# A change to a kernel

A Trainium2 kernel in raw Bass. Each change is traced through the code before it is run; then its result is given, and at the end why.

## The inputs

From the reference program:

~~~python
D_MODEL = 1024
BATCH = 1
SEQ = 512
DEPTH = 2
N_CONV_LAYERS = DEPTH // 2
N_ATTN_LAYERS = DEPTH - N_CONV_LAYERS
CONV_WIDTH = 31
WINDOW_DILATIONS = ((128, 1), (512, 4), (2048, 16))
N_GROUPS = len(WINDOW_DILATIONS)
HEADS_PER_GROUP = 8
HEAD_DIM = 128
GROUP_WIDTH = HEADS_PER_GROUP * HEAD_DIM
Q_WIDTH = N_GROUPS * GROUP_WIDTH
ATTN_OUT_WIDTH = HEADS_PER_GROUP * HEAD_DIM
ATTN_BLOCK = 128
ROPE_THETA = 500000.0
ROT_DIM = HEAD_DIM // 4
NEG_INF = -1e30
N_EXPERTS = 64
TOP_K = 8
EXPERT_DIM = 256
SHARED_DIM = 256
ROUTED_SCALE = 2.5
MOE_ROWS = 128
DEEPNORM_ALPHA = (2.0 * DEPTH) ** 0.25
DEEPNORM_BETA = (8.0 * DEPTH) ** -0.25
LN_EPS = 1e-5
kernel_name = "yoco_conformer_dilated_attn_moe"
_drawn_inputs = setup_inputs
def setup_inputs(seed: int = 0) -> dict:
    key = jax.random.key(seed)
    ks = iter(jax.random.split(key, 32))
    f32 = jnp.float32
    def nrm(shape, scale):
        return jax.random.normal(next(ks), shape, f32) * scale
    D = D_MODEL
    nA, nB = N_CONV_LAYERS, N_ATTN_LAYERS
    return {
        "x": nrm((BATCH, SEQ, D), 1.0),
        "positions": jnp.broadcast_to(jnp.arange(SEQ, dtype=jnp.int32), (BATCH, SEQ)),
        "ln1_g": 1.0 + nrm((DEPTH, D), 0.02),
        "ln1_b": nrm((DEPTH, D), 0.02),
        "ln2_g": 1.0 + nrm((DEPTH, D), 0.02),
        "ln2_b": nrm((DEPTH, D), 0.02),
        "conv_w_in": nrm((nA, D, 2 * D), D ** -0.5),
        "conv_b_in": nrm((nA, 2 * D), 0.02),
        "conv_w_dw": nrm((nA, CONV_WIDTH, D), CONV_WIDTH ** -0.5),
        "conv_b_dw": nrm((nA, D), 0.02),
        "conv_ln_g": 1.0 + nrm((nA, D), 0.02),
        "conv_ln_b": nrm((nA, D), 0.02),
        "conv_w_out": nrm((nA, D, D), D ** -0.5 * DEEPNORM_BETA),
        "conv_b_out": nrm((nA, D), 0.02),
        "w_kv": nrm((D, 2 * Q_WIDTH), D ** -0.5),
        "attn_w_q": nrm((nB, D, Q_WIDTH), D ** -0.5),
        "attn_w_o": nrm((nB, ATTN_OUT_WIDTH, D), ATTN_OUT_WIDTH ** -0.5 * DEEPNORM_BETA),
        "router_w": nrm((DEPTH, D, N_EXPERTS), D ** -0.5),
        "router_bias": nrm((DEPTH, N_EXPERTS), 0.01),
        "exp_w_gate": nrm((DEPTH, N_EXPERTS, D, EXPERT_DIM), D ** -0.5),
        "exp_w_up": nrm((DEPTH, N_EXPERTS, D, EXPERT_DIM), D ** -0.5),
        "exp_w_down": nrm((DEPTH, N_EXPERTS, EXPERT_DIM, D), EXPERT_DIM ** -0.5 * DEEPNORM_BETA),
        "sh_w_gate": nrm((DEPTH, D, SHARED_DIM), D ** -0.5),
        "sh_w_up": nrm((DEPTH, D, SHARED_DIM), D ** -0.5),
        "sh_w_down": nrm((DEPTH, SHARED_DIM, D), SHARED_DIM ** -0.5 * DEEPNORM_BETA),
    }
def setup_inputs(seed=0):
    import zlib
    import numpy as np
    out = dict(_drawn_inputs(seed))
    spreads = {}
    factors = {'conv_ln_b': 2.699, 'conv_b_in': 2.946, 'conv_ln_g': 2.91}
    for name, (base, spread) in spreads.items():
        noise = np.random.default_rng([zlib.crc32(name.encode()), seed]).standard_normal(out[name].shape)
        drawn = base * np.exp(spread * noise) if base else spread * noise
        out[name] = __import__('jax').numpy.asarray(drawn.astype(out[name].dtype))
    for name, factor in factors.items():
        out[name] = (out[name] * factor).astype(out[name].dtype)
    return out
~~~

## The kernel

This version passes the check below. Parts that the changes do not touch are left out, as marked.

~~~python
from contextlib import ExitStack
import numpy as np
import concourse.bass as bass
from concourse import mybir
F32 = mybir.dt.float32
I32 = mybir.dt.int32
U32 = mybir.dt.uint32
F32R = mybir.dt.float32r
ALU = mybir.AluOpType
ACT = mybir.ActivationFunctionType
AXX = mybir.AxisListType.X
P = 128
D = 1024
KT = D // P
T = 512
NT = T // P
# ... lines 17 to 19 left out
QW = 3 * D
# ... lines 21 to 24 left out
NB = E + OVER
CH = 2048
SLOTS = 6
PIECES = 3
ALPHA = float(4.0 ** 0.25)
EPS = 1e-5
NEG = -1e30
QSCALE = float(128 ** -0.5)
ROUTED_SCALE = 2.5
MAGIC = 12582912.0
TWO_PI = (6.28125, 0.0019350051879882812, 3.0198280420415554e-07)
PI_LO = 3.1415925
def build(nc, x, positions, ln1_g, ln1_b, ln2_g, ln2_b, conv_w_in, conv_b_in, conv_w_dw, conv_b_dw,
# ... lines 38 to 44 stand in the diff
    with ctx:
        def sb(name, shape, dt=F32):
            return ctx.enter_context(nc.sbuf_tensor(name, shape, dt))
        def sem(name):
            return ctx.enter_context(nc.semaphore(name))
        ident = sb("ident", [P, P])
        before = sb("before", [P, P])
        ones = sb("ones", [P, P])
        inv_d = sb("inv_d", [P, P])
# ... lines 54 to 57 left out
        imod = sb("imod", [P, P], I32)
        RW = sb("RW", [P, 2, KT, E])
        RB = sb("RB", [P, 2, E])
        LNG = sb("LNG", [P, D])
        LNB = sb("LNB", [P, D])
        cosT = sb("cosT", [32, T])
        sinT = sb("sinT", [32, T])
# ... lines 65 to 67 left out
        IDX = sb("IDX", [P, NB], U32)
        GTAB = sb("GTAB", [P, NB])
        IDXG = sb("IDXG", [P, 2], U32)
        IDXS = sb("IDXS", [P, 2], U32)
        base1 = sb("base1", [P, E])
        over_c = sb("over_c", [P, E])
        erow = sb("erow", [1, NB], I32)
# ... lines 75 to 83 left out
        extra = sb("extra", [1, 1], I32)
        etmp = sb("etmp", [32, 2], I32)
# ... lines 86 to 88 left out
        s8i = sb("s8i", [P, NT * 8], I32)
        b8i = sb("b8i", [P, NT * 8], I32)
        p8i = sb("p8i", [P, NT * 8], I32)
# ... lines 92 to 108 left out
        X, XT, BIG, W = lay_out([("X", [NT, D], F32),
                                 ("XT", [KT, T], F32),
                                 ("BIG", [23552], F32),
                                 ("W", [SLOTS, CH], F32)])
        WL0, WL1, WH, XL, _, XH = lay_out([("WL0", [2, CH], F32R), ("WL1", [2, CH], F32R), ("WH", [2, 2, CH], F32R),
                                           ("XL", [2, D], F32R), ("to_XH", [15616 - 10240], F32), ("XH", [2, D], F32R)])
        WL = (WL0, WL1)
        _, XTH, _, RAW, PH, PL, XTL = lay_out([("to_XTH", [NT, D], F32), ("XTH", [KT, T], F32R), ("to_RAW", [23552], F32),
                                               ("RAW", [PIECES, D], F32), ("PH", [PIECES, D], F32R),
                                               ("PL", [PIECES, D], F32R), ("XTL", [KT, T], F32R)])
        sb("all_layouts", [P, 2 * NT * D + 23552 + 3 * PIECES * D + KT * T])
        def big(at, *shape):
            n = int(np.prod(shape))
            ap = BIG[:, at:at + n]
            if len(shape) == 2:
                return ap.rearrange("p (a b) -> p a b", a=shape[0])
            if len(shape) == 3:
                return ap.rearrange("p (a b c) -> p a b c", a=shape[0], b=shape[1])
            return ap
        HALO = TAPS - 1
        HP = big(0, KT, HALO + T)
        Y = big(4352, KT, T)
        SG = big(8448, 2, T)
        SQ = big(9472, 2, T)
        RS = big(10496, T)
        DWR = BIG[0:TAPS, 11008:11008 + D]
        ROT = BIG[0:32, 16384:16384 + 4 * T].rearrange("p (a b) -> p a b", a=4)
        POSI = BIG[0:32, 18432:18432 + T]
        BOUT = big(15360, D)
        TP = big(18944, 4, T)
        Y2 = big(20992, 4, T)
        V = BIG[:, 0:12288].rearrange("p (g n c) -> p g n c", g=3, n=NT)
        O0 = big(12288, NT, D)
        O12 = big(0, NT, D)
        QT = big(16384, 2, 2, T)
        KTT = big(18432, 2, 2, T)
        PR = big(20480, NT, 256)
        PRT = big(21504, 8, P)
        RT = BIG[0:32, 22528:22528 + 2 * T].rearrange("p (a b) -> p a b", a=2)
        OT = big(4096, HEADS, T)
        SC, BI, BR, MK, GS, GT, SLM = (big(256 * i, NT, E) for i in range(7))
        EQ = BIG[:, 2048:4096].rearrange("p (n j e) -> p n j e", n=NT, j=8)
        EG = BIG[:, 4096:6144].rearrange("p (n j e) -> p n j e", n=NT, j=8)
        SLs = big(7424, 2, F)
        UPs = big(7936, 2, F)
        HSs = big(8448, 2, F)
        HTs = big(8960, 2, F)
# ... lines 156 to 161 stand in the diff
        SLm = big(19712, 2, F)
        Hm = big(20224, 2, F)
        HTm = big(20736, 2, F)
        s_vec, s_posd, s_zero = sem("vec_loaded"), sem("pos_loaded"), sem("zeros_stored")
        s_xin = [sem(f"x_loaded{n}") for n in range(NT)]
        s_rw = sem("router_loaded")
        s_gb = sem("ln_vectors_loaded")
        s_w = [sem(f"chunk{i}_loaded") for i in range(SLOTS)]
        s_cst = sem("constants_ready")
# ... lines 171 to 178 left out
        s_mu, s_yc, s_sq, s_vm = sem("mean_ready"), sem("centred"), sem("squared"), sem("variance_steps")
        s_std, s_t, s_z = sem("conv_std"), sem("conv_normed"), sem("conv_silu")
        s_mix = [sem(f"mix{i}_product") for i in range(2)]
        s_res = sem("residual_added")
        s_nvar, s_nstd, s_norm = sem("norm_variance"), sem("norm_std"), sem("norm_out")
        s_xr = [sem(f"xrows_stored{i}") for i in range(2)]
        s_rt = sem("router_logits")
        s_sc = sem("router_scores")
        s_mk = sem("router_mask")
# ... lines 188 to 195 stand in the diff
        s_ssl = [sem(f"shared_silu{i}") for i in range(2)]
        s_sh = [sem(f"shared_hidden{i}") for i in range(2)]
        s_sht = [sem(f"shared_hidden_T{i}") for i in range(2)]
        s_she = [sem(f"shared_hidden_T_copied{i}") for i in range(2)]
        s_sy = [sem(f"shared_product{i}") for i in range(2)]
        s_sye = [sem(f"shared_out{i}") for i in range(2)]
        s_ax = [sem("acc_low_tile"), sem("acc_high_tile")]
        s_acc = [[sem(f"acc_stored{i}_{k}") for k in range(2)] for i in range(2)]
        s_xg0 = [sem(f"gather_cleared{i}") for i in range(2)]
        s_mw = [[sem(f"expert_w{i}_{k}") for k in range(SLOTS)] for i in range(2)]
        s_ga = [[sem(f"gathered{i}_{k}") for k in range(2)] for i in range(2)]
        s_tx = [sem(f"gather_transposed{i}") for i in range(2)]
        s_xh = [sem(f"rows_high{i}") for i in range(2)]
        s_xl = [sem(f"rows_low{i}") for i in range(2)]
        s_wh = [sem(f"weights_high{i}") for i in range(2)]
        s_wl = [sem(f"weights_low{i}") for i in range(2)]
        s_gu = [sem(f"gate_up{i}") for i in range(2)]
        s_sl = [sem(f"expert_silu{i}") for i in range(2)]
        s_hd = [sem(f"expert_hidden{i}") for i in range(2)]
        s_ht = [sem(f"hidden_transposed{i}") for i in range(2)]
        s_he = [sem(f"hidden_T_copied{i}") for i in range(2)]
# ... lines 217 to 223 stand in the diff
        s_s, s_m, s_p = sem("scores_ready"), sem("row_max_ready"), sem("probs_ready")
        s_pt, s_pte = sem("probs_transposed"), sem("probs_T_copied")
        s_o, s_oe = sem("pv_product"), sem("pv_copied")
        s_st0, s_st1 = sem("stats_out"), sem("stats_in")
        s_ic = [sem(f"indices_copied{i}") for i in range(2)]
        s_go = sem("indirect_dmas_released")
        s_veh = sem("v_copied_odd")
        s_dve_w = sem("mix_exponents")
        s_wexp, s_wts = sem("mix_exp"), sem("mix_weighted")
# ... lines 233 to 255 left out
        for i, (key, src, k, freed) in enumerate(order):
            if i == n_first:
                freed_first = list(owner)
                for g in range(3):
                    for hf in range(2):
                        at = QW + g * D + hf * 512
                        pieces += [w_kv[2 * P * q:2 * P * (q + 1), at:at + 512].rearrange("(k p) n -> p k n", p=P)
                                   for q in range(4)]
                for h, g in [(h, 0) for h in range(HEADS)] + [(h, g) for h in range(HEADS) for g in (1, 2)]:
                    at = g * D + h * P
# ... lines 266 to 292 left out
        def _(sp):
# ... lines 294 to 298 left out
            def ln_vectors(r):
# ... lines 300 to 302 left out
                sp.dma_start(LNG[:, :], g[r // 2:r // 2 + 1, :].broadcast_to([P, D])).then_inc(s_gb, 16)
                sp.dma_start(LNB[:, :], b[r // 2:r // 2 + 1, :].broadcast_to([P, D])).then_inc(s_gb, 16)
            def store_xrows(l):
                for n in range(NT):
                    sp.wait_ge(s_norm, 2 * NT * l + n + 1)
                    sp.dma_start(xrows[n * P:(n + 1) * P, :], X[:, n, :]).then_inc(s_xr[l], 16)
            def moe(l):
                freed = freed_first if l == 0 else freed_last
                def load(slot, e):
                    s, c = slot // 3, slot % 3
                    if c < 2:
                        src = (exp_w_gate, exp_w_up)[c][l, bass.ds(e, 1)].rearrange("e (p k) n -> p (e k) n", p=P)
                        dst = W[:, slot, :].rearrange("p (k n) -> p k n", k=KT)
                    else:
                        src = exp_w_down[l, bass.ds(e, 1)].rearrange("e (k p) n -> p (e k) n", p=P)
                        dst = W[:, slot, :].rearrange("p (k n) -> p k n", k=2)
                    sp.dma_start(dst, src).then_inc(s_mw[l][slot], 16)
                def store_acc(n):
                    sp.wait_ge(s_ax[n // 2], 2 * l + n % 2 + 1)
                    sp.dma_start(acc[n * P:(n + 1) * P, :], AXB[:, n % 2, :]).then_inc(s_acc[l][n % 2], 16)
# ... lines 323 to 337 left out
                n = sp.value_load(extra[0:1, 0:1], min_val=0, max_val=OVER // 2) + E // 2
                def load_gate_up(b, s):
                    e = sp.value_load(erow[0:1, bass.ds(b, 1)], min_val=0, max_val=E - 1)
# ... lines 341 to 343 left out
                def load_down(b, s):
                    e = sp.value_load(erow[0:1, bass.ds(b, 1)], min_val=0, max_val=E - 1)
                    sp.wait_ge(s_yd[l], b - 1)
                    load(3 * s + 2, e)
                load_gate_up(2, 0)
                with sp.Fori(0, n - 2) as it:
                    load_gate_up(it * 2 + 3, 1)
                    load_down(it * 2 + 2, 0)
                    load_gate_up(it * 2 + 4, 0)
                    load_down(it * 2 + 3, 1)
# ... lines 354 to 363 stand in the diff
                sp.dma_start(vec_rows[at:at + k, :], v.rearrange("a (k p) -> (a k) p", p=P)).then_inc(s_vec, 16)
            sp.dma_start(DWR, conv_w_dw[0]).then_inc(s_vec, 16)
            for n in range(NT):
                sp.dma_start(X[:, n, :], x[0, n * P:(n + 1) * P, :]).then_inc(s_xin[n], 16)
            load_chunk(0)
            load_chunk(1)
            sp.dma_start(POSI.bitcast(I32), positions.broadcast_to([32, T])).then_inc(s_posd, 16)
            sp.dma_start(invf[:, :], inv_freq).then_inc(s_posd, 16)
            for i in range(2, 6):
                load_chunk(i)
            sp.dma_start(BOUT, conv_b_out.broadcast_to([P, D])).then_inc(s_gb, 16)
            ln_vectors(0)
            for l in range(2):
# ... lines 377 to 383 stand in the diff
            ln_vectors(1)
            n0 = moe(0)
            sp.wait_ge(s_yd[0], n0 * 2)
            for j, src in enumerate(pieces):
                if j == PIECES:
                    ln_vectors(2)
                if j >= PIECES:
                    sp.wait_ge(s_pl, j - PIECES + 1)
                sp.dma_start(RAW[:, j % PIECES, :].rearrange("p (k n) -> p k n", k=src.shape[1]), src).then_inc(piece_at[j][0], 16)
# ... lines 393 to 399 left out
            sp.dma_start(statP[:, 0, :, :], stat_ex[0].rearrange("(i j) c -> i j c", j=NT)).then_inc(s_st1, 16)
            sp.dma_start(statN[:, 1, :, :], stat_ex[1].rearrange("(n p) c -> p n c", p=P)).then_inc(s_st1, 16)
            for i in range(n_first + SLOTS, len(plan)):
                load_chunk(i)
            store_xrows(1)
            ln_vectors(3)
            moe(1)
            for n in range(NT):
# ... lines 408 to 414 stand in the diff
            def link(ins):
                chain[0] += 1
                ins.then_inc(s_pool, 1)
                pool.wait_ge(s_pool, chain[0])
            pool.memset(XG[:, 0, :], 0.0)
            pool.memset(ones[:, :], 1.0)
            pool.memset(inv_d[:, :], 1.0 / D)
            pool.memset(eps[:, :], EPS)
# ... lines 423 to 430 left out
            pool.iota(pcol[:, 1:2], [[0, 1]], base=T + 1, channel_multiplier=1, allow_small_or_imprecise_dtypes=True)
# ... lines 432 to 452 left out
                pool.affine_select(out=mask_far[:, h * P:(h + 1) * P], in_=mask_far[:, h * P:(h + 1) * P],
                                   compare_op=ALU.is_ge, fill=NEG, base=0, pattern=[[-1, P]],
                                   channel_multiplier=1).then_inc(s_cst, 1)
            for j in range(KT):
                for w in range(1, POOL_TAPS):
                    i = j * POOL_TAPS + w
                    pool.wait_ge(s_tp, i + 1)
                    pool.tensor_tensor(Y[:, j, :], Y[:, j, :], TP[:, i % 4, :], ALU.add).then_inc(s_yp, 1)
# ... lines 461 to 467 stand in the diff
                    if n >= 2:
                        pool.wait_ge(s_sht[l], n - 1)
                    pool.tensor_tensor(HSs[:, n % 2, :], SLs[:, n % 2, :], UPs[:, n % 2, :], ALU.mult).then_inc(s_sh[l], 1)
                    if n in (1, 2):
                        mix_in(l, n - 1)
# ... lines 473 to 540 stand in the diff
                pool.tensor_tensor(AXB[:, n % 2, :], AXB[:, n % 2, :], YS[:, n % 2, :], ALU.add).then_inc(s_ax[0], 1)
            moe(0)
            moe(1)
        @block.scalar
        def _(act):
            A = nc.scalar.activation
            def xt_low(q):
                n = q % NT
                act.wait_ge(s_xps, q + 1)
# ... lines 550 to 564 left out
            def moe(l):
# ... lines 566 to 587 left out
                n = act.value_load(extra[0:1, 0:1], min_val=0, max_val=OVER // 2) + E // 2
                act.wait_ge(s_ax[1], 2 * l + 2)
                act.wait_ge(s_xr[l], 16 * NT)
                def rows_high(b, s):
                    act.wait_ge(s_tx[l], b + 1)
                    A(XH[:, s, :], PS[:, 0:2, :].rearrange("p a t -> p (a t)"), ACT.Copy).then_inc(s_xh[l], 1)
                def weights_high(b, s, it):
                    for c in range(2):
                        act.wait_ge(s_mw[l][3 * s + c], it * 16 + 16)
                        A(WH[:, s, c, :], W[:, 3 * s + c, :], ACT.Copy).then_inc(s_wh[l], 1)
# ... lines 598 to 607 stand in the diff
                        weights_high(b + 2, s, it + 1)
                    if more or s == 0:
# ... lines 610 to 616 stand in the diff
                silu(0, 0)
                step(0, 0, 0, True)
                step(1, 1, 0, True)
# ... lines 620 to 627 stand in the diff
            for n in range(NT):
                xt_low(n)
            act.wait_ge(s_vev, 2)
            for j in range(KT):
                act.wait_ge(s_ag, j + 1)
                if j >= 2:
                    act.wait_ge(s_h, j - 1)
                A(SG[:, j % 2, :], PS[:, 2 + j % 2, :], ACT.Sigmoid, bias=vecT[:, 8 + j:9 + j]).then_inc(s_sg, 1)
                act.wait_ge(s_h, j + 1)
                for w in range(POOL_TAPS):
                    i = j * POOL_TAPS + w
                    tap, weight = HP[:, j, w:w + T], dwT[:, j, w:w + 1]
# ... lines 640 to 727 left out
        def _(dve):
            v = nc.vector
            chain = [0]
            def link(ins):
                chain[0] += 1
                ins.then_inc(s_dve, 1)
                dve.wait_ge(s_dve, chain[0])
# ... lines 735 to 746 left out
            def norm_round(r):
                dve.wait_ge(s_gb, 16 + 32 * (r + 1))
                for n in range(NT):
                    if r % 2 == 0:
                        l = r // 2
                        dve.wait_ge(s_mix[l], n + 1)
                        b = 2 * (n % 2)
                        link(v.scalar_tensor_tensor(X[:, n, :].rearrange("p (a b) -> p a b", a=2),
                                                    X[:, n, :].rearrange("p (a b) -> p a b", a=2), ALPHA,
                                                    PS[:, b:b + 2, :], ALU.mult, ALU.add))
# ... lines 757 to 763 stand in the diff
                    v.bn_aggr(mv[:, :], bns[:, :, :]).then_inc(s_nvar, 1)
                    dve.wait_ge(s_nstd, NT * r + n + 1)
                    link(v.reciprocal(rstd1[:, :], std1[:, :]))
                    link(v.scalar_tensor_tensor(X[:, n, :], X[:, n, :], mv[:, 0:1], LNG[:, :], ALU.subtract, ALU.mult))
                    v.scalar_tensor_tensor(X[:, n, :], X[:, n, :], rstd1[:, :], LNB[:, :], ALU.mult, ALU.add).then_inc(s_norm, 1)
                    if r < 3 and n >= 1:
                        xt_high(NT * (r + 1) + n - 1)
                if r < 3:
                    xt_high(NT * (r + 1) + NT - 1)
            def route(l):
# ... lines 774 to 776 left out
                rb = RB[:, l:l + 1, :].broadcast_to([P, NT, E])
                link(v.tensor_tensor(BI, SC, rb, ALU.add))
# ... lines 779 to 786 left out
                link(v.tensor_tensor(GS, SC, MK, ALU.mult))
                link(v.tensor_reduce(gsum[:, :], GS, AXX, ALU.add))
                link(v.reciprocal(grec[:, :], gsum[:, :]))
                link(v.tensor_scalar(grec[:, :], grec[:, :], ROUTED_SCALE, None, ALU.mult))
                link(v.tensor_tensor(GT, GS, grec[:, :].unsqueeze(2).broadcast_to([P, NT, E]), ALU.mult))
# ... lines 792 to 795 left out
                link(v.tensor_tensor(cnt[:, 3:4], cnt[:, 0:1], cnt[:, 1:2], ALU.add))
                link(v.tensor_tensor(cnt[:, 3:4], cnt[:, 3:4], cnt[:, 2:3], ALU.add))
                v.tensor_scalar(cntB[:, :], ones[0:E, :], cnt[:, 3:4], None, ALU.mult).then_inc(s_cb, 1)
                dve.wait_ge(s_ob, l + 1)
                link(v.tensor_copy(obs[:, :], PS[:, 2, 128:129 + E]))
                link(v.scalar_tensor_tensor(delta[:, :], obs[:, 0:E], float(P), over_c[:, :], ALU.mult, ALU.add))
                pos = PS[:, 1, 0:256].rearrange("p (n e) -> p n e", n=NT)
                link(v.scalar_tensor_tensor(SLM, pos, float(P), delta[:, :].unsqueeze(1).broadcast_to([P, NT, E]),
                                            ALU.is_ge, ALU.mult))
                link(v.tensor_tensor(SLM, SLM, pos, ALU.add))
                link(v.tensor_tensor(SLM, SLM, base1[:, :].unsqueeze(1).broadcast_to([P, NT, E]), ALU.add))
                link(v.tensor_tensor(SLM, SLM, MK, ALU.mult))
# ... lines 808 to 810 left out
                for n in range(NT):
                    last = v.tensor_tensor(EQ[:, n], SLM[:, n:n + 1, :].broadcast_to([P, 8, E]),
                                           s8[:, n, :].unsqueeze(2).broadcast_to([P, 8, E]), ALU.is_equal)
                link(last)
                for n in range(NT):
                    last = v.tensor_tensor(EG[:, n], EQ[:, n], GT[:, n:n + 1, :].broadcast_to([P, 8, E]), ALU.mult)
                link(last)
                link(v.tensor_reduce(g8[:, :, :], EG, AXX, ALU.add))
                s8f = s8[:, :, :].rearrange("p n j -> p (n j)")
                link(v.tensor_scalar(s8i[:, :], s8f, -1.0, None, ALU.add))
                v.tensor_scalar(b8i[:, :], s8i[:, :], 7, None, ALU.logical_shift_right)
                link(v.tensor_scalar(p8i[:, :], s8i[:, :], 127, None, ALU.bitwise_and))
                v.tensor_copy(b8[:, :], b8i[:, :])
# ... lines 824 to 830 stand in the diff
                                         b8n.broadcast_to([P, 8, NB]), ALU.is_equal))
                    v.tensor_tensor(PJ[:, s], iota_f[:, :].unsqueeze(1).broadcast_to([P, 8, P]),
                                    p8n.broadcast_to([P, 8, P]), ALU.is_equal)
# ... lines 834 to 840 stand in the diff
                link(v.tensor_scalar(scratch[0:1, 2:3], scratch[0:1, 1:2], 0.0, None, ALU.add))
# ... lines 842 to 848 stand in the diff
                link(v.tensor_copy(GTAB[:, :], PS[:, 0, 256 + NB:256 + 2 * NB]))
                v.tensor_scalar(IDX[:, :], tabf[:, :], -1.0, None, ALU.add).then_inc(s_tab, 1)
            def moe(l):
                route(l)
                dve.wait_ge(s_tab, 2 * l + 2)
                for m in (2, 3):
                    dve.wait_ge(s_sye[l], 2 * m + 2)
                    dve.wait_ge(s_acc[l][m % 2], 16)
                    v.scalar_tensor_tensor(AXB[:, m % 2, :], X[:, m, :], ALPHA, YS[:, m % 2, :],
                                           ALU.mult, ALU.add).then_inc(s_ax[1], 1)
                n = dve.value_load(extra[0:1, 0:1], min_val=0, max_val=OVER // 2) + E // 2
# ... lines 860 to 867 left out
                        dve.wait_ge(s_wh[l], b * 2 + 1 + c)
                        v.tensor_tensor(WL[s][:, c, :], W[:, 3 * s + c, :], WH[:, s, c, :].bitcast(F32),
                                        ALU.subtract).then_inc(s_wl[l], 1)
                def hidden(b, s):
                    dve.wait_ge(s_sl[l], b + 1)
                    if not (isinstance(b, int) and b < 2):
                        dve.wait_ge(s_ht[l], b - 1)
                    v.scalar_tensor_tensor(Hm[:, s, :], SLm[:, s, :], GTAB[:, bass.ds(b, 1)], PS[:, 3 + s, F:2 * F],
                                           ALU.mult, ALU.mult).then_inc(s_hd[l], 1)
# ... lines 877 to 888 stand in the diff
                    if more or s == 0:
# ... lines 890 to 907 stand in the diff
            link(v.tensor_scalar(imod[:, :], imod[:, :], 3, None, ALU.bitwise_and))
            v.tensor_scalar(mask_far[:, P:256], imod[:, :], 0.0, NEG, ALU.not_equal, ALU.mult).then_inc(s_ang, 1)
            dve.wait_ge(s_posd, 32)
            link(v.tensor_copy(ROT[:, 2, :], POSI.bitcast(I32)))
            link(v.tensor_scalar(ROT[:, 2, :], ROT[:, 2, :], invf[:, :], None, ALU.mult))
            link(v.tensor_scalar(ROT[:, 3, :], ROT[:, 2, :], float(1.0 / (2.0 * np.pi)), None, ALU.mult))
            link(v.tensor_scalar(ROT[:, 3, :], ROT[:, 3, :], MAGIC, None, ALU.add))
            link(v.tensor_scalar(ROT[:, 3, :], ROT[:, 3, :], MAGIC, None, ALU.subtract))
            for c in TWO_PI:
                link(v.scalar_tensor_tensor(ROT[:, 2, :], ROT[:, 3, :], -c, ROT[:, 2, :], ALU.mult, ALU.add))
            v.tensor_scalar(ROT[:, 0, :], ROT[:, 2, :], -PI_LO, PI_LO, ALU.max, ALU.min).then_inc(s_ang, 1)
            link(v.tensor_scalar(ROT[:, 1, :], ROT[:, 2, :], float(np.pi / 2), None, ALU.add))
            link(v.tensor_scalar(ROT[:, 3, :], ROT[:, 1, :], float(np.pi), float(-2.0 * np.pi), ALU.is_gt, ALU.mult))
            link(v.tensor_tensor(ROT[:, 1, :], ROT[:, 1, :], ROT[:, 3, :], ALU.add))
# ... lines 922 to 924 left out
            def glu(j):
                dve.wait_ge(s_sg, j + 1)
                v.scalar_tensor_tensor(HP[:, j, HALO:], PS[:, j % 2, :], vecT[:, j:j + 1], SG[:, j % 2, :],
                                       ALU.add, ALU.mult).then_inc(s_h, 1)
            def join(j):
                dve.wait_ge(s_yp, (j + 1) * (POOL_TAPS - 1))
                v.tensor_tensor(Y[:, j, :], Y[:, j, :], Y2[:, 2 * (j % 2), :], ALU.add).then_inc(s_y, 1)
            for j in range(KT):
# ... lines 933 to 936 left out
                for w in range(POOL_TAPS, TAPS):
                    to = Y2[:, 2 * (j % 2) + (w - POOL_TAPS) % 2, :]
                    tap, weight = HP[:, j, w:w + T], dwT[:, j, w:w + 1]
# ... lines 940 to 942 left out
                    if w < POOL_TAPS + 2:
                        v.tensor_scalar(to, tap, weight, None, ALU.mult).then_inc(s_dve, 1)
                    else:
                        v.scalar_tensor_tensor(to, tap, weight, to, ALU.mult, ALU.add).then_inc(s_dve, 1)
# ... lines 947 to 949 left out
                link(v.tensor_tensor(Y2[:, 2 * (j % 2), :], Y2[:, 2 * (j % 2), :], Y2[:, 2 * (j % 2) + 1, :], ALU.add))
# ... lines 951 to 957 left out
            for j in range(KT):
                dve.wait_ge(s_sq, KT)
                v.tensor_tensor(Y[:, j, :], Y[:, j, :], RS, ALU.mult).then_inc(s_t, 1)
# ... lines 961 to 964 left out
            link(v.tensor_scalar(sinT[:, :], sinT[:, :], sgn[:, :], None, ALU.mult))
# ... lines 966 to 980 left out
            def rotate(i, g, par, item):
                swap = list(range(16, 32)) + list(range(16))
                for w, dst in enumerate((QT, KTT)):
# ... lines 984 to 999 left out
                    link(v.tensor_tensor(r1, srcv, cs, ALU.mult))
                    link(v.tensor_tensor(r0, r0, sn, ALU.mult))
                    v.tensor_tensor(src, RT[:, 0, :], RT[:, 1, :], ALU.add).then_inc(s_rot, 1)
            def row_max(u):
# ... lines 1004 to 1007 left out
                if u < 8:
                    v.tensor_tensor(S[:, 0, :], S[:, 0, :], mask_first[:, :], ALU.add)
                    link(v.tensor_tensor(S[:, 1:4, :], S[:, 1:4, :], mask_near[:, :].unsqueeze(1).broadcast_to([P, 3, 256]),
                                         ALU.add))
                else:
                    link(v.tensor_tensor(S, S, mask_far[:, :].unsqueeze(1).broadcast_to([P, 4, 256]), ALU.add))
                link(v.tensor_reduce(mx[:, :], S, AXX, ALU.max))
                v.tensor_scalar(st[:, :, h], mx[:, :], -QSCALE, None, ALU.mult).then_inc(s_m, 1)
# ... lines 1016 to 1036 left out
            for d, st in enumerate((statN, statP)):
                dve.wait_ge(s_wexp, 2 * d + 2)
                for k in range(2):
                    last = v.tensor_tensor(wt[:, d, 2 + k], wt[:, d, k], st[:, k, :, HEADS:2 * HEADS], ALU.mult)
                link(last)
                link(v.tensor_tensor(wt[:, d, 2], wt[:, d, 2], wt[:, d, 3], ALU.add))
                link(v.reciprocal(wt[:, d, 2], wt[:, d, 2]))
                link(v.tensor_tensor(wt[:, d, 3], wt[:, d, d], wt[:, d, 2], ALU.mult))
            for d, o in enumerate((O0, O12)):
                for n in range(NT):
                    on = o[:, n, :].rearrange("p (h c) -> p h c", h=HEADS)
                    v.tensor_tensor(on, on, wt[:, d, 3, n, :].unsqueeze(2).broadcast_to([P, HEADS, P]),
                                    ALU.mult).then_inc(s_wts, 1)
            dve.wait_ge(s_otn, 2 * NT)
            for n in range(NT):
                for hf in range(2):
# ... lines 1053 to 1056 left out
                    v.tensor_tensor(dst, dst, src, ALU.add).then_inc(s_ote, 1)
# ... lines 1058 to 1061 left out
        def _(pe):
            mm = nc.tensor.matmul
            def x_T(q):
                r, n = q // NT, q % NT
                if r == 0:
                    pe.wait_ge(s_xin[n], 16)
# ... lines 1068 to 1072 left out
                for k in range(KT):
                    last = nc.tensor.transpose(PS[:, 4 + 2 * (n % 2) + k // 4, (k % 4) * P:(k % 4 + 1) * P],
                                               X[:, n, k * P:(k + 1) * P], ident[:, :])
# ... lines 1076 to 1105 left out
            def moe(l):
# ... lines 1107 to 1141 left out
                for n in range(NT):
                    last = mm(PS[0:E, 2, 0:2], MK[:, n, :], ones[:, 0:2], start=(n == 0), stop=(n == NT - 1))
                last.then_inc(s_pos, 1)
                sh_gate_up(1)
                pe.wait_ge(s_cb, l + 1)
                mm(PS[:, 2, 128:128 + E], cntB[:, :], before[0:E, 0:E], start=True, stop=True)
                mm(PS[:, 2, 128 + E:130 + E], cntB[:, :], ones[0:E, 0:2], start=True, stop=True).then_inc(s_ob, 1)
                sh_down(0)
                sh_gate_up(2)
# ... lines 1151 to 1161 stand in the diff
                pe.wait_ge(s_sye[l], 2 * NT)
                n = pe.value_load(extra[0:1, 0:1], min_val=0, max_val=OVER // 2) + E // 2
                def rows_T(b, s, it):
                    pe.wait_ge(s_ga[l][s], it * 16 + 16)
                    if not (isinstance(b, int) and b == 0):
                        pe.wait_ge(s_xl[l], b)
                    for k in range(KT):
                        last = nc.tensor.transpose(PS[:, k // 4, (k % 4) * P:(k % 4 + 1) * P],
                                                   XG[:, s, :].rearrange("p (c k) -> p k c", k=KT)[:, k, :], ident[:, :])
                    last.then_inc(s_tx[l], 1)
                def gate_up(b, s):
                    pe.wait_ge(s_xl[l], b + 1)
                    pe.wait_ge(s_wl[l], b * 2 + 2)
                    if not (isinstance(b, int) and b < 2):
# ... lines 1176 to 1183 left out
                def hidden_T(b, s):
                    pe.wait_ge(s_hd[l], b + 1)
                    if not (isinstance(b, int) and b == 0):
# ... lines 1187 to 1190 left out
                def down_proj(b, s, it):
                    pe.wait_ge(s_he[l], b + 1)
                    pe.wait_ge(s_mw[l][3 * s + 2], it * 16 + 16)
                    if not (isinstance(b, int) and b == 0):
# ... lines 1195 to 1202 left out
                def step(b, s, it, more):
                    hidden_T(b, s)
                    if more or s == 0:
                        gate_up(b + 1, 1 - s)
                    if more:
                        rows_T(b + 2, s, it + 1)
                    down_proj(b, s, it)
# ... lines 1210 to 1212 left out
                step(0, 0, 0, True)
                step(1, 1, 0, True)
                with pe.Fori(1, n - 1) as it:
                    step(it * 2, 0, it, True)
                    step(it * 2 + 1, 1, it, True)
                step(n * 2 - 2, 0, n - 1, False)
                step(n * 2 - 1, 1, n - 1, False)
# ... lines 1220 to 1353 left out
def kernel(**inputs):
# ... lines 1355 to 1358 left out
    for name in _INS:
        a = np.ascontiguousarray(inputs[name])
        arrays[f"in_{name}"] = a
        args.append(nc.dram_tensor(f"in_{name}", a.shape, mybir.dt.from_np(a.dtype), kind="ExternalInput").ap())
    freq = np.float32(500000.0) ** (-np.arange(16, dtype=np.float32) * np.float32(2.0) / np.float32(32.0))
    arrays["inv_freq"] = np.concatenate([freq, freq]).astype(np.float32).reshape(32, 1)
    args.append(nc.dram_tensor("inv_freq", (32, 1), F32, kind="ExternalInput").ap())
    args.append(nc.dram_tensor("out", (1, T, D), F32, kind="ExternalOutput").ap())
# ... lines 1367 to 1369 left out
~~~

## The check

Each version is built for the chip and then run in the instruction-level simulator with its race detector on. The run must end, and the outputs must be finite and agree with the reference within bounds. A version can fail by a data race, a semaphore race, a deadlock, NaN or inf, wrong values, a read of memory that it has not written, or a refusal by the build. The simulator fills memory that was never written with NaN and refuses most reads of bytes that still belong to an earlier tile.

## Change 1, to the kernel above

~~~diff
--- before.py
+++ after.py
@@ -38,7 +38,8 @@
           conv_ln_g, conv_ln_b, conv_w_out, conv_b_out, w_kv, attn_w_q, attn_w_o, router_w, router_bias,
           exp_w_gate, exp_w_up, exp_w_down, sh_w_gate, sh_w_up, sh_w_down, inv_freq, out):
     xrows = nc.dram_tensor("xrows", [T, D], F32, kind="Internal").ap()
-    acc = nc.dram_tensor("acc", [T + P, D], F32, kind="Internal").ap()
+    acc = nc.dram_tensor("acc", [T, D], F32, kind="Internal").ap()
+    acc_odd = [nc.dram_tensor(f"acc_odd{i}", [T, D], F32, kind="Internal").ap() for i in range(2)]
     etab = nc.dram_tensor("etab", [2, OVER], I32, kind="Internal").ap()
     stat_ex = nc.dram_tensor("stat_ex", [2, T, 2 * HEADS], F32, kind="Internal").ap()
     ctx = ExitStack()
@@ -156,6 +157,7 @@
         YS = big(9472, 2, D)
         AXB = big(11520, 2, D)
         XG = big(13568, 2, D)
+        XO = big(13568, NT, D)
         YB = big(17664, 2, D)
         PJ = BIG[:, 17664:19712].rearrange("p (s j q) -> p s j q", s=2, j=8)
         RR = BIG[:, 19712:22784].rearrange("p (s j b) -> p s j b", s=2, j=8)
@@ -188,8 +190,8 @@
         s_pos = sem("ranks_ready")
         s_cb = sem("counts_spread")
         s_ob = sem("overflow_bases")
-        s_pj = [sem(f"onehots{i}") for i in range(2)]
-        s_tb = [sem(f"table_steps{i}") for i in range(2)]
+        s_pj = sem("onehots")
+        s_tb = sem("table_steps")
         s_tab = sem("tables_ready")
         s_et, s_er = sem("etab_stored"), sem("erow_loaded")
         s_sgu = [sem(f"shared_gate_up{i}") for i in range(2)]
@@ -217,7 +219,7 @@
         s_yd = [sem(f"expert_out{i}") for i in range(2)]
         s_ya = [sem(f"expert_out_low_copied{i}") for i in range(2)]
         s_yv = [sem(f"expert_out_high_copied{i}") for i in range(2)]
-        s_scat = [sem(f"scattered{i}") for i in range(2)]
+        s_scat = [[sem(f"scattered{i}_{k}") for k in range(2)] for i in range(2)]
         s_ph, s_pl = sem("piece_high"), sem("piece_low")
         s_v, s_ve = sem("v_product"), sem("v_copied")
         s_qk, s_qke, s_rot, s_rots = sem("qk_product"), sem("qk_copied"), sem("qk_rotated"), sem("qk_shuffled")
@@ -354,10 +356,11 @@
                 load_gate_up(n * 2 - 1, 1)
                 load_down(n * 2 - 2, 0)
                 load_down(n * 2 - 1, 1)
+                sp.wait_ge(s_scat[l][0], n * 16)
+                sp.wait_ge(s_scat[l][1], n * 16)
                 for t in range(NT):
-                    if t == 0:
-                        sp.wait_ge(s_scat[l], n * 32)
                     sp.dma_start(X[:, t, :], acc[t * P:(t + 1) * P, :]).then_inc(s_xin[t], 16)
+                    sp.dma_start(XO[:, t, :], acc_odd[l][t * P:(t + 1) * P, :]).then_inc(s_xin[t], 16)
                 return n
             for row, (v, k) in enumerate(((conv_b_in, 16), (conv_b_dw, 8), (conv_ln_g, 8), (conv_ln_b, 8))):
                 at = (0, 16, 24, 32)[row]
@@ -377,7 +380,9 @@
                 sp.dma_start(RW[:, l, :, :], router_w[l].rearrange("(k p) e -> p k e", p=P)).then_inc(s_rw, 16)
                 sp.dma_start(RB[:, l, :], router_bias[l:l + 1, :].broadcast_to([P, E])).then_inc(s_rw, 16)
             sp.wait_ge(s_cst, 1)
-            sp.dma_start(acc[T:T + P, :], XG[:, 0, :]).then_inc(s_zero, 16)
+            for l in range(2):
+                sp.dma_start(acc_odd[l].rearrange("(n p) d -> p n d", p=P),
+                             XG[:, 0:1, :].broadcast_to([P, NT, D])).then_inc(s_zero, 16)
             for i in range(6, n_first):
                 load_chunk(i)
             store_xrows(0)
@@ -408,7 +413,7 @@
                 sp.wait_ge(s_norm, 3 * NT + n + 1)
                 sp.dma_start(out[0, n * P:(n + 1) * P, :], X[:, n, :]).then_inc(s_out, 16)
             sp.wait_ge(s_out, 16 * NT)
-            sp.wait_ge(s_zero, 16)
+            sp.wait_ge(s_zero, 32)
         @block.gpsimd
         def _(pool):
             chain = [0]
@@ -461,7 +466,7 @@
                     pool.wait_ge(s_yp, j * (POOL_TAPS - 1) + w)
             def moe(l):
                 pool.wait_ge(s_norm, 2 * NT * l + NT)
-                pool.wait_ge(s_zero, 16)
+                pool.wait_ge(s_zero, 32)
                 link(pool.memset(XG[:, 0:2, :], 0.0))
                 for n in range(NT):
                     pool.wait_ge(s_ssl[l], 2 * n + 2)
@@ -473,68 +478,42 @@
                 pool.wait_ge(s_tab, 2 * l + 2)
                 pool.wait_ge(s_xr[l], 16 * NT)
                 n = pool.value_load(extra[0:1, 0:1], min_val=0, max_val=OVER // 2) + E // 2
-                def some_slots(b):
-                    return [pool.value_load(IDX[i:i + 1, bass.ds(b, 1)].bitcast(I32), min_val=0, max_val=T + P)
-                            for i in (48, 64, 80, 96)]
-                def by_size(slots, rows):
-                    slot48, slot64, slot80, slot96 = slots
-                    with pool.If(slot64 < T):
-                        with pool.If(slot96 < T):
-                            rows(P)
-                        with pool.Else():
-                            with pool.If(slot80 < T):
-                                rows(96)
-                            with pool.Else():
-                                rows(80)
-                            pool.sem_inc(s_go, 1)
-                        pool.sem_inc(s_go, 1)
-                    with pool.Else():
-                        with pool.If(slot48 < T):
-                            rows(64)
-                        with pool.Else():
-                            rows(48)
-                        pool.sem_inc(s_go, 1)
                 def gather(b, s):
-                    slots = some_slots(b)
                     pool.tensor_copy(IDXG[:, s:s + 1], IDX[:, bass.ds(b, 1)]).then_inc(s_ic[l], 1)
                     pool.wait_ge(s_ic[l], b + 1 if isinstance(b, int) and b < 3 else b * 2 - 2)
                     pool.sem_inc(s_go, 1)
-                    def rows(r):
-                        pool.indirect_dma_start(XG[0:r, s, :], None, xrows,
-                                                bass.IndirectOffsetOnAxis(IDXG[0:r, s:s + 1], axis=0),
-                                                bounds_check=T - 1, oob_is_err=False).then_inc(s_ga[l][s], 16)
-                    by_size(slots, rows)
-                def scatter(b, s, copies):
-                    slots = some_slots(b)
+                    pool.indirect_dma_start(XG[:, s, :], None, xrows, bass.IndirectOffsetOnAxis(IDXG[:, s:s + 1], axis=0),
+                                            bounds_check=T - 1, oob_is_err=False).then_inc(s_ga[l][s], 16)
+                def scatter(b, s, it, copies):
                     pool.tensor_copy(IDXS[:, s:s + 1], IDX[:, bass.ds(b, 1)]).then_inc(s_ic[l], 1)
                     pool.wait_ge(s_ic[l], copies)
                     pool.wait_ge(s_ya[l], b + 1)
                     pool.wait_ge(s_yv[l], b + 1)
-                    if not (isinstance(b, int) and b == 0):
-                        pool.wait_ge(s_scat[l], b * 16)
+                    if not (isinstance(b, int) and b < 2):
+                        pool.wait_ge(s_scat[l][s], it * 16)
                     pool.sem_inc(s_go, 1)
-                    def rows(r):
-                        pool.indirect_dma_start(acc, bass.IndirectOffsetOnAxis(IDXS[0:r, s:s + 1], axis=0), YB[0:r, s, :],
-                                                None, compute_op=ALU.add).then_inc(s_scat[l], 16)
-                    by_size(slots, rows)
+                    pool.indirect_dma_start((acc, acc_odd[l])[s], bass.IndirectOffsetOnAxis(IDXS[:, s:s + 1], axis=0),
+                                            YB[:, s, :], None, bounds_check=T - 1, oob_is_err=False,
+                                            compute_op=ALU.add).then_inc(s_scat[l][s], 16)
                 gather(0, 0)
                 gather(1, 1)
                 pool.wait_ge(s_tx[l], 1)
                 gather(2, 0)
                 for k in range(2):
                     pool.wait_ge(s_acc[l][k], 16 * NT // 2)
-                def step(b, s):
+                def step(b, s, it):
                     pool.wait_ge(s_tx[l], b + 2)
                     gather(b + 3, 1 - s)
-                    scatter(b, s, b * 2 + 5)
-                step(0, 0)
-                step(1, 1)
+                    scatter(b, s, it, b * 2 + 5)
+                step(0, 0, 0)
+                step(1, 1, 0)
                 with pool.Fori(1, n - 2) as it:
-                    step(it * 2, 0)
-                    step(it * 2 + 1, 1)
-                step(n * 2 - 4, 0)
-                for k in range(3):
-                    scatter(n * 2 - 3 + k, (1 + k) % 2, n * 4 - 2 + k)
+                    step(it * 2, 0, it)
+                    step(it * 2 + 1, 1, it)
+                step(n * 2 - 4, 0, n - 2)
+                scatter(n * 2 - 3, 1, n - 2, n * 4 - 2)
+                scatter(n * 2 - 2, 0, n - 1, n * 4 - 1)
+                scatter(n * 2 - 1, 1, n - 1, n * 4)
             def mix_in(l, n):
                 link(pool.tensor_scalar(AXB[:, n % 2, :], X[:, n, :], ALPHA, None, ALU.mult))
                 pool.wait_ge(s_sye[l], 2 * n + 2)
@@ -598,10 +577,10 @@
                 def silu(b, s):
                     act.wait_ge(s_gu[l], b + 1)
                     A(SLm[:, s, :], PS[:, 3 + s, 0:F], ACT.Silu).then_inc(s_sl[l], 1)
-                def out_low(b, s):
+                def out_low(b, s, it):
                     act.wait_ge(s_yd[l], b + 1)
                     if not (isinstance(b, int) and b < 2):
-                        act.wait_ge(s_scat[l], (b - 1) * 16)
+                        act.wait_ge(s_scat[l][s], it * 16)
                     A(YB[:, s, 0:512], PS[:, 5, :], ACT.Copy).then_inc(s_ya[l], 1)
                 def step(b, s, it, more):
                     if more:
@@ -610,7 +589,7 @@
                         silu(b + 1, 1 - s)
                     if more:
                         rows_high(b + 2, s)
-                    out_low(b, s)
+                    out_low(b, s, it)
                 for s in range(2):
                     rows_high(s, s)
                     weights_high(s, s, 0)
@@ -620,8 +599,8 @@
                 with act.Fori(1, n - 1) as it:
                     step(it * 2, 0, it, True)
                     step(it * 2 + 1, 1, it, True)
-                step(n * 2 - 2, 0, None, False)
-                step(n * 2 - 1, 1, None, False)
+                step(n * 2 - 2, 0, n - 1, False)
+                step(n * 2 - 1, 1, n - 1, False)
             act.wait_ge(s_vps, 1)
             A(vecT[:, :], PS[:, 0, 0:40], ACT.Copy).then_inc(s_vev, 1)
             A(dwT[:, :, :], PS[:, 1, 0:KT * TAPS].rearrange("p (k t) -> p k t", k=KT), ACT.Copy).then_inc(s_vev, 1)
@@ -757,7 +736,8 @@
                         if l == 0:
                             link(v.tensor_tensor(X[:, n, :], X[:, n, :], BOUT, ALU.add))
                     else:
-                        dve.wait_ge(s_xin[n], 16 * (r // 2 + 2))
+                        dve.wait_ge(s_xin[n], 16 + 32 * (r // 2 + 1))
+                        link(v.tensor_tensor(X[:, n, :], X[:, n, :], XO[:, n, :], ALU.add))
                     for h in range(2):
                         last = v.bn_stats(bns[:, h, :], X[:, n, h * 512:(h + 1) * 512])
                     link(last)
@@ -824,7 +804,7 @@
                 link(v.tensor_copy(p8[:, :], p8i[:, :]))
                 for n in range(NT):
                     if n >= 2:
-                        dve.wait_ge(s_tb[l], n - 1)
+                        dve.wait_ge(s_tb, NT * l + n - 1)
                     s = n % 2
                     b8n, p8n = (a[:, 8 * n:8 * n + 8].unsqueeze(2) for a in (b8, p8))
                     link(v.tensor_tensor(RR[:, s, :, 0:NB], iota_f[:, 0:NB].unsqueeze(1).broadcast_to([P, 8, NB]),
@@ -834,7 +814,7 @@
                     link(v.tensor_tensor(RR[:, s, :, NB:2 * NB], RR[:, s, :, 0:NB],
                                          g8[:, n, :].unsqueeze(2).broadcast_to([P, 8, NB]), ALU.mult))
                     v.tensor_scalar(RR[:, s, :, 0:NB], RR[:, s, :, 0:NB], pcol[:, 2 + n:3 + n], None,
-                                    ALU.mult).then_inc(s_pj[l], 1)
+                                    ALU.mult).then_inc(s_pj, 1)
                 v.tensor_scalar(tabf[0:32, 0:E], obs[0:32, 1:E + 1], pcol[0:32, 0:1], 0.0,
                                 ALU.is_le, ALU.add, accum_out=scratch[0:32, 0:1])
                 link(v.tensor_scalar(scratch[0:1, 1:2], obs[0:1, E:E + 1], 1.0, None, ALU.add))
@@ -842,7 +822,7 @@
                 link(v.tensor_scalar(etmp[:, 1:2], scratch[0:32, 0:1], float(E - 1), None, ALU.min))
                 link(v.tensor_scalar(etmp[0:1, 0:1], scratch[0:1, 2:3], 0.0, None, ALU.add))
                 v.tensor_scalar(extra[0:1, 0:1], etmp[0:1, 0:1], 1, None, ALU.logical_shift_right).then_inc(s_tab, 1)
-                dve.wait_ge(s_tb[l], NT)
+                dve.wait_ge(s_tb, NT * l + NT)
                 link(v.tensor_scalar(tabf[:, :], PS[:, 0, 256:256 + NB], 0.0, pcol[:, 1:2],
                                      ALU.is_equal, ALU.mult))
                 link(v.tensor_tensor(tabf[:, :], tabf[:, :], PS[:, 0, 256:256 + NB], ALU.add))
@@ -877,12 +857,12 @@
                 def hidden_T(b, s):
                     dve.wait_ge(s_ht[l], b + 1)
                     v.tensor_copy(HTm[:, s, :], PS[:, 2, 0:F]).then_inc(s_he[l], 1)
-                def out_high(b, s):
+                def out_high(b, s, it):
                     dve.wait_ge(s_yd[l], b + 1)
                     if not (isinstance(b, int) and b < 2):
-                        dve.wait_ge(s_scat[l], (b - 1) * 16)
+                        dve.wait_ge(s_scat[l][s], it * 16)
                     v.tensor_copy(YB[:, s, 512:D], PS[:, 6, :]).then_inc(s_yv[l], 1)
-                def step(b, s, more):
+                def step(b, s, it, more):
                     hidden_T(b, s)
                     if more:
                         weights_low(b + 2, s)
@@ -890,18 +870,18 @@
                         hidden(b + 1, 1 - s)
                     if more:
                         rows_low(b + 2, s)
-                    out_high(b, s)
+                    out_high(b, s, it)
                 for s in range(2):
                     rows_low(s, s)
                     weights_low(s, s)
                 hidden(0, 0)
-                step(0, 0, True)
-                step(1, 1, True)
+                step(0, 0, 0, True)
+                step(1, 1, 0, True)
                 with dve.Fori(1, n - 1) as it:
-                    step(it * 2, 0, True)
-                    step(it * 2 + 1, 1, True)
-                step(n * 2 - 2, 0, False)
-                step(n * 2 - 1, 1, False)
+                    step(it * 2, 0, it, True)
+                    step(it * 2 + 1, 1, it, True)
+                step(n * 2 - 2, 0, n - 1, False)
+                step(n * 2 - 1, 1, n - 1, False)
             for n in range(NT):
                 xt_high(n)
             dve.wait_ge(s_pool, 1)
@@ -1151,11 +1131,11 @@
                 sh_down(1)
                 sh_gate_up(3)
                 for n in range(NT):
-                    pe.wait_ge(s_pj[l], n + 1)
+                    pe.wait_ge(s_pj, NT * l + n + 1)
                     for j in range(8):
                         last = mm(PS[:, 0, 256:256 + 2 * NB], PJ[:, n % 2, j, :], RR[:, n % 2, j, :],
                                   start=(n == 0 and j == 0), stop=(n == NT - 1 and j == 7))
-                    last.then_inc(s_tb[l], 1)
+                    last.then_inc(s_tb, 1)
                 sh_down(2)
                 sh_down(3)
                 pe.wait_ge(s_tab, 2 * l + 2)
~~~

### Trace

1. Hunks in order.
 - `acc` shrinks to [T, D]; `acc_odd[0..1]` are new DRAM tensors.
 - `XO = big(13568, NT, D)`, BIG elements 13568..17664.
 - `s_pj` and `s_tb` go from two semaphores each to one; `s_scat` goes from two to four.
 - SP's end of `moe` waits on both parities and loads `X` and `XO`, both on `s_xin[t]`.
 - SP zeroes both `acc_odd` from `XG[:, 0:1, :]`; `s_zero` waits become 32.
 - Pool drops the `by_size` branches. Gather and scatter handle 128 rows with a bounds check. Scatter goes to `(acc, acc_odd[l])[s]` and waits on its own parity.
 - `out_low` and `out_high` wait on `s_scat[l][s]` at `it * 16`.
 - `norm_round` waits 16 + 32·(r//2+1) and adds `XO`.
 - The table loop's waits take an `NT * l` offset.

2. Semaphore total: `s_scat` adds two, `s_pj` and `s_tb` drop one each. The net is zero, so the limit is no closer.

3. Does `XO` overwrite live data? X takes 0..4096, XT 4096..8192, and BIG starts at 8192. In the second layout XH starts at 4096+4096+8192+2048+5376 = 23808, which is BIG 15616. `XO` therefore covers XG (13568..15616) and XH (15616..17664) and ends where YB starts. SP first waits for n·16 on both parities. The final scatters need `s_ya` and `s_yv`, which need `s_yd` for their blocks, and PE's `down_proj` follows the last `rows_T` and `gate_up`. XG and XH are finished by then. `BOUT` (15360..16384) is read in round 0 only. Later writers there are QT at 16384 and O0 at 12288; the lines that first write them are left out. They belong to attention over all 512 normalised columns, after DVE has read `XO`. The next XG memset waits for `s_norm` 2·NT+NT = 12. This closes on the printed lines.

4. Are the `s_xin` counts right? The initial load gives 16 and each layer adds 32. Round 1 waits 16+32 = 48, round 3 waits 16+64 = 80. Both are the full totals, so the two DMAs sharing a semaphore do no harm. The `XO` add is linked before `bn_stats`. Closed.

5. Who writes `acc_odd` first? SP's two zero DMAs, after `s_cst`. The source is `XG[:, 0, :]`, the first Pool memset, the same source bytes as before, and the zero step is on a source, which may repeat. Pool waits `s_zero` 32 before it clears XG and thus before any scatter. `acc` is filled by `store_acc`, and Pool waits 32 on each `s_acc[l][k]`. Closed.

6. Do full-size transfers name bad rows? `tabf` gets T+1+p for an empty slot and IDX subtracts one, giving T+p, at least 512. `bounds_check=T - 1, oob_is_err=False` skips it in both directions. Skipped XG rows hold the zeros of the memset or older gathered rows; empty slots are not scattered. Each block names a token at most once, so no destination repeats within one DMA. Values: even blocks go on top of `ALPHA`·X plus shared output in `acc`, odd blocks onto zero, and DVE sums the two. Closed.

7. Are accumulates to one tensor serialised? Block b = 2·it+s has `it` earlier scatters of its parity. b=2 waits 16 on parity 0, b=3 waits 16 on parity 1; a middle b = 2·it waits it·16. Tail: b=2n-4 with n-2, b=2n-3 with n-2, b=2n-2 with n-1, b=2n-1 with n-1. All agree. YB[s] is rewritten only after the same count in `out_low` and `out_high`. Closed.

8. `s_pj`/`s_tb`: layer 1 has PE waits 5..8 and DVE waits 5, 6 then 8. Single incrementers, increasing thresholds. Closed.

9. What about the index copy? `scatter` begins `pool.tensor_copy(IDXS[:, s:s + 1], ...)`, before `pool.wait_ge(s_scat[l][s], it * 16)`. IDXS has two columns, so the copy for block b overwrites the indices of scatter b-2. Is that scatter known to be finished?

10. Old code: scatter(b-1) waited for (b-1)·16 on one counter, which covers scatters 0..b-2; the copy for b came after. So the column was free by way of the neighbouring scatter's wait. That wait has gone. Now scatter(b-1) waits on the other parity only, and shows that b-3 is done.

11. Trip b=2 by hand. Pool: scatter(0) is issued with IDXS column 0 and `s_scat[l][0]`. In step(1) come `s_tx` ≥ 3, gather(4), and scatter(1), which waits `s_ya` ≥ 2 and `s_yv` ≥ 2 and has no `s_scat` wait because b < 2. In step(2) come `s_tx` ≥ 4, gather(5), then the copy into IDXS column 0. Only afterwards comes `wait_ge(s_scat[l][0], 16)`.

12. Does another wait imply that scatter(0) finished? `s_ya` ≥ 2 comes from `out_low(1)`, which waits on no scatter. `s_tx` ≥ 4 is `rows_T(3)` in PE's step(1), after `gate_up(2)`; it needs `s_xl`, `s_wl` and the gather. Gather(3) was issued before scatter(0), so its completion proves nothing about it. The first Act or DVE wait on `s_scat[l][0]` ≥ 16 is in `out_low(2)`/`out_high(2)`, whose increments Pool awaits after the copy. No path exists.

13. A middle trip b = 2·it is the same: scatter(b-1) waits `s_ya` ≥ b, that is `out_low(b-1)`, which waited on parity 1 only. `rows_T(b+1)` depends on DVE's `rows_low(b)` and `weights_low(b)` in step b-2, before `out_high(b)`. The last trip, b = 2n-1, differs only in parity: scatter(2n-2) waits on parity 0.

14. Does program order on Pool save it? The Trainium skill (DMA page) says the completion semaphore is the ordering an author has, and that SWDGE descriptors are generated on the Q7 cores. It does not say when the offset column is last read. The GPSIMD page warns that consecutive Pool instructions are not a barrier between Q7 cores, and the copy writes all eight cores' partitions. If the offsets count as an operand of the DMA until completion, the copy is an unordered write against a read. If they count as consumed at issue on Pool, it is harmless. The printed lines do not settle this. IDXG, in contrast, is free by `s_tx` ≥ b+2, since `rows_T(b+1)` waited for gather(b+1).

15. Weighing: counts, layout, values and bounds all close. One ordering was lost: the IDXS column rewritten with scatter b-2 unproven, from b=2 on. The forecast is a data race on IDXS, with a pass remaining possible if offsets are taken at issue.

Verdict before the run: it fails with a data race (chance of passing: 40 in 100).

### Result

The version failed with a data race.

~~~text
RaceCondition: Single-core race (core 0)
WRITE(IDXS) without proper synchronization with prior op READ(IDXS) that updates scattered0_0 to 16, but this WRITE only waited on scattered0_0 >= 0.
Prior Instruction I-1149 :  PL DMACopy out=[dt.float32@acc_set:[[1024, 512], [1, 1024]]] in=[dt.float32@BIG_set+17664:[[23552, 128], [1, 1024]], dt.uint32@IDXS_set:[[2, 128], [1, 1]], R[Pool_val_511_1147]] queue=qPoolDynamic mode=Copy oob_is_err=False cce_op=AluOpType.add single_packet=False ant_dge_precooked=False  update:S[scattered0_0]+=16
Current Instruction I-1191 :  PL TensorCopy out=[dt.uint32@IDXS_set:[[2, 128], [1, 1]]] in=[dt.uint32@IDX_set:R[Pool_tmp_1194][[96, 128], [1, 1]]]  update:S[indices_copied0]++1
~~~

## Trying a fix

Steps 9 to 13 found this fault. I-1149 is layer 0's scatter(0), which reads column 0 of `IDXS`; I-1191 is the copy for block 2. It has waited for 0 of the 16 on `scattered0_0`. The parity wait must precede the copy.

~~~diff
--- before.py
+++ after.py
@@ -486,10 +486,10 @@
                                             bounds_check=T - 1, oob_is_err=False).then_inc(s_ga[l][s], 16)
                 def scatter(b, s, it, copies):
+                    if not (isinstance(b, int) and b < 2):
+                        pool.wait_ge(s_scat[l][s], it * 16)
                     pool.tensor_copy(IDXS[:, s:s + 1], IDX[:, bass.ds(b, 1)]).then_inc(s_ic[l], 1)
                     pool.wait_ge(s_ic[l], copies)
                     pool.wait_ge(s_ya[l], b + 1)
                     pool.wait_ge(s_yv[l], b + 1)
-                    if not (isinstance(b, int) and b < 2):
-                        pool.wait_ge(s_scat[l][s], it * 16)
                     pool.sem_inc(s_go, 1)
                     pool.indirect_dma_start((acc, acc_odd[l])[s], bass.IndirectOffsetOnAxis(IDXS[:, s:s + 1], axis=0),
~~~

Before block b's copy, Pool now waits for all `it` earlier scatters of that parity, b-2 included, and the accumulate stays behind the same wait. Those scatters are already issued, so the earlier wait closes no cycle, and no `s_ic` count moves. Layer 1's first copies follow `s_norm`, itself behind SP's waits on both parities. The remaining risk is a second fault that this early stop hid, such as `XO` against the left-out attention lines. Chance of passing: 88 in 100.

The patched version passed the check.

The pass confirms that the moved wait closes the race in the simulator; the patched version was not run on a chip. It cures the fault and gives up one overlap: a block's index copy can no longer run while the scatter two blocks earlier is in flight. "must precede the copy" is too strict: four columns of `IDXS`, used in turn, would leave b-4 proven by scatter(b-2)'s wait. `IDXG` needs no such repair.

## Why change 1 failed

An indirect DMA's offset column counts as read until its completion semaphore arrives: the checker's message names `IDXS` as a read of the scatter. On a chip, the Trainium skill (DMA page) gives the completion semaphore as the ordering an author has; whether this overwrite does harm there was not run. Before the change, scatter(b-1)'s wait on the shared counter protected the column.

The trace in hindsight. The forecast was right. Steps 9 to 12 decided it: the two columns, the lost single-counter wait, the hand run of block 2, and the check that no other wait implies that scatter(0) finished.

Step 13 is false in a detail: the last trip "differs only in parity". A middle step also runs `pool.wait_ge(s_tx[l], b + 2)` and `gather(b + 3, 1 - s)` before its scatter; the last three scatters run neither. The lost ordering is the same there.

Step 14's doubt, whether offsets count until completion or until issue, is settled for the checker: until completion. For a chip it stays open. Step 3 says "This closes on the printed lines", which is false: its close on QT and O0 rested on left-out lines. The patched version's pass shows no fault there. No second fault appeared.

To carry over. When one completion counter is split by parity, list every buffer that the old wait freed for the neighbouring block, index columns of indirect DMAs included. Check that before each rewrite some wait, the new one or another, shows that the earlier use of those bytes has finished.
